# A change to a kernel

A Trainium2 kernel in Tile. Each change is traced through the code before it is run; then its result is given, and at the end why.

## The inputs

From the reference program:

~~~python
D_MODEL = 1024
BATCH = 1
SEQ = 256
DEPTH = 2
MIX_WIDTH = D_MODEL
N_HEADS = 8
QK_NOPE_DIM = 64
QK_ROPE_DIM = 32
V_HEAD_DIM = 64
Q_LORA_RANK = 384
KV_LORA_RANK = 256
ATTN_WIDTH = N_HEADS * V_HEAD_DIM
ROPE_THETA = 10000.0
Q_BLOCK = 128
CONV_WIDTH = MIX_WIDTH - ATTN_WIDTH
CONV_GROUPS = 8
CONV_K = 3
PROJ_SPLITS = (Q_LORA_RANK, KV_LORA_RANK, QK_ROPE_DIM, CONV_WIDTH, CONV_WIDTH, CONV_WIDTH)
PROJ_WIDTH = sum(PROJ_SPLITS)
D_FF = 2816
FFN_RESIDUAL = 0.5
N_MOD = 9
EPS = 1e-6
kernel_name = "hybrid_mla_shortconv_macaron_adaln"
_drawn_inputs = setup_inputs
def setup_inputs(seed: int = 0) -> dict:
    key = jax.random.key(seed)
    ks = iter(jax.random.split(key, 32))
    L, D = DEPTH, D_MODEL
    def nrm(shape, scale):
        return jax.random.normal(next(ks), shape, jnp.float32) * scale
    def gain(shape):
        return 1.0 + nrm(shape, 0.05)
    x = nrm((BATCH, SEQ, D), 1.0)
    c = nrm((BATCH, D), 1.0)
    offset = jax.random.randint(next(ks), (BATCH, 1), 0, 4096, dtype=jnp.int32)
    positions = offset + jnp.arange(SEQ, dtype=jnp.int32)[None, :]
    return {
        "x": x, "c": c, "positions": positions,
        "w_ada": nrm((L, D, N_MOD * D), 0.3 * D ** -0.5),
        "b_ada": nrm((L, N_MOD * D), 0.01),
        "ffn1_norm": gain((L, D)),
        "ffn1_w_gu": nrm((L, D, 2 * D_FF), D ** -0.5),
        "ffn1_w_down": nrm((L, D_FF, D), D_FF ** -0.5),
        "mix_norm": gain((L, D)),
        "w_in": nrm((L, D, PROJ_WIDTH), D ** -0.5),
        "q_a_norm": gain((L, Q_LORA_RANK)),
        "w_uq": nrm((L, Q_LORA_RANK, N_HEADS * (QK_NOPE_DIM + QK_ROPE_DIM)), Q_LORA_RANK ** -0.5),
        "kv_a_norm": gain((L, KV_LORA_RANK)),
        "w_ukv": nrm((L, KV_LORA_RANK, N_HEADS * (QK_NOPE_DIM + V_HEAD_DIM)), KV_LORA_RANK ** -0.5),
        "conv_w": nrm((L, CONV_K, CONV_WIDTH), CONV_K ** -0.5),
        "attn_out_norm": gain((L, ATTN_WIDTH)),
        "conv_out_norm": gain((L, CONV_WIDTH)),
        "w_o": nrm((L, MIX_WIDTH, D), MIX_WIDTH ** -0.5),
        "ffn2_norm": gain((L, D)),
        "ffn2_w_gu": nrm((L, D, 2 * D_FF), D ** -0.5),
        "ffn2_w_down": nrm((L, D_FF, D), D_FF ** -0.5),
        "final_norm": gain((D,)),
    }
def setup_inputs(seed=0):
    import zlib
    import numpy as np
    out = dict(_drawn_inputs(seed))
    spreads = {}
    factors = {'q_a_norm': 2.984, 'ffn2_norm': 2.702}
    for name, (base, spread) in spreads.items():
        noise = np.random.default_rng([zlib.crc32(name.encode()), seed]).standard_normal(out[name].shape)
        drawn = base * np.exp(spread * noise) if base else spread * noise
        out[name] = __import__('jax').numpy.asarray(drawn.astype(out[name].dtype))
    for name, factor in factors.items():
        out[name] = (out[name] * factor).astype(out[name].dtype)
    return out
~~~

## The kernel

This version passes the check below. Parts that the changes do not touch are left out, as marked.

~~~python
import math
from contextlib import ExitStack
from fractions import Fraction
import numpy as np
import concourse.bass as bass
import concourse.tile as tile
from concourse import mybir
from concourse._compat import with_exitstack
F32 = mybir.dt.float32
F32R = mybir.dt.float32r
I32 = mybir.dt.int32
AF = mybir.ActivationFunctionType
ALU = mybir.AluOpType
AX = mybir.AxisListType
P = 128
L = 2
D = 1024
S = 256
KD = D // P
FF = 2816
NJ = FF // P
H = 8
QR = 384
KVR = 256
AW = 512
CW = 512
# ... lines 27 to 32 stand in the diff
ADA_ORDER = [(0, m * 8 + i) for i in range(8) for m in (1, 0)]
for _l in range(L):
    for _g in ((2, 4), (3,), (5, 7), (6,)):
        ADA_ORDER += [(_l, m * 8 + i) for i in range(8) for m in _g]
    _n = _l + 1 < L
    ADA_ORDER += [(l, m * 8 + i) for i in range(8) for l, m in ((_l, 8), (_l + 1, 1))[:1 + _n]]
    ADA_ORDER += [(_l + 1, i) for i in range(8)] if _n else []
SM_L = NA + 8 * 3 + 3 + 2 + 12 + 4 + 4
C_MASK = 0
C_ID = 384
C_W = 512
O_FREQ = L * SM_L + 8
O_SGN = O_FREQ + 1
O_HPI = O_FREQ + 2
O_EPS = O_FREQ + 3
SM_W = O_FREQ + 4
# ... lines 49 to 76 left out
def _const_cols():
    r = np.arange(P)
    c = np.zeros((P, 4), np.float32)
    c[:, 0] = np.array(INV_FREQ, np.float32)[r // 8]
    c[:, 1] = -1.0
    c[:, 2] = np.float32(math.pi / 2)
    c[:, 3] = EPS
    return c
@with_exitstack
def trunk(ctx: ExitStack, tc, x_d, c_d, pos_d, small_d, cst_d, ada_d, gu1_d, dn1_d, win_d, up_d, wo_d, gu2_d, dn2_d, out_d):
    nc = tc.nc
    one = ctx.enter_context(tc.tile_pool(name="one", bufs=1))
    wp = ctx.enter_context(tc.tile_pool(name="wp", bufs=3))
# ... lines 90 to 96 stand in the diff
        return f"{s}_{uid[0]}"
    def f32(ap):
        return ap.bitcast(F32)
    def ps_tile():
        return psp.tile([P, 2, 512], F32, tag="ps", name=nm("ps"))
    def work(shape, tag, bufs=2, dt=F32):
        return wk.tile(shape, dt, tag=tag, name=nm(tag), bufs=bufs)
    x = one.tile([P, KD, S], F32, name="x")
    cb = one.tile([P, D], F32, name="cb")
    small = one.tile([P, SM_W], F32, name="small")
    cst = one.tile([P, C_W], F32, name="cst")
    uH = one.tile([P, KD, S + 2], F32R, name="uH")
    uL = one.tile([P, KD, S], F32R, name="uL")
    ones = one.tile([P, P], F32, name="ones")
    tq = one.tile([P, S], F32, name="tq")
    tk = one.tile([P, S], F32, name="tk")
    pi = one.tile([P, 32], I32, name="pi")
    c1 = one.tile([1, D], F32, tag="aH", name="c1")
# ... lines 115 to 120 stand in the diff
    def sm(l, off, n=1):
        return small[:, l * SM_L + off:l * SM_L + off + n]
    O_N = {0: NA, 1: NA + 8, 2: NA + 16}
    O_QN, O_KVN, O_CW, O_AN, O_CN = NA + 24, NA + 27, NA + 29, NA + 41, NA + 45
    mods = [one.tile([P, NA], F32, name=f"mod{l}") for l in range(L)]
# ... lines 126 to 156 stand in the diff
        stream += [(gu1_d[l, j], CH, 2, WHOLE * P if l == 0 and j < 8 else 0) for j in range(NJ)]
        stream += [(dn1_d[l, j], CH, 2) for j in range(11)]
        up = [(up_d[l, :, a:a + n], n, 2) for a, n in ((0, CH), (CH, 1536), (CH + 1536, 768), (CH + 2304, 768))]
        wi = [(win_d[l, j], CH, 2) for j in range(9)]
        stream += wi[0:3] + up[0:2] + wi[3:4] + up[2:3] + wi[4:5] + up[3:4] + wi[5:9]
# ... lines 162 to 259 stand in the diff
        nc.scalar.activation(dH, src, AF.Copy, scale=scale)
    def lo_of(dL, dH, src, scale=None):
        if scale is None:
            nc.vector.tensor_tensor(dL, src, f32(dH), ALU.subtract)
        else:
            nc.vector.scalar_tensor_tensor(dL, src, scale, f32(dH), ALU.mult, ALU.subtract)
    class Pre:
        def __init__(self, l, sub):
            self.l, self.sub = l, sub
            self.gs = work([P, 8], "gs", 2)
            self.stat = Stat(D)
# ... lines 271 to 449 stand in the diff
        ckv, cq, conv, V, K = mf[:, 0:2], mf[:, 2:5], mf[:, 5:9], mf[:, 9:13], mf[:, 13:21]
        attn = mf[:, 0:4]
        ckvH, ckvL, cqH, cqL = mr[:, 0:2], mr[:, 2:4], mr[:, 4:7], mr[:, 7:10]
        atH, atL, cvH, cvL = mr[:, 0:4], mr[:, 10:14], mr[:, 14:18], mr[:, 18:22]
        Vv = V.rearrange("p a b -> p (a b)")
        ident = cst[:, C_ID:C_ID + P]
# ... lines 456 to 555 stand in the diff
            ps = ps_tile()
            for e in range(2):
# ... lines 558 to 602 stand in the diff
            for e in range(2):
# ... lines 604 to 716 stand in the diff
                if m % 4 == 0:
                    w = chunk()
                for k in range(4):
# ... lines 720 to 741 stand in the diff
            return one.tile([P, 32], F32, name=nm("ro"))
        ang = w("cc", 3)
        do(nc.vector.tensor_copy, ang, pi)
        do(ts, ang, ang, small[:, O_FREQ:O_FREQ + 1], None, ALU.mult)
        def rnd(dst, src, f):
            do(ts, dst, src, f, MAGIC, ALU.mult, ALU.add)
            do(ts, dst, dst, MAGIC, None, ALU.subtract)
        def fma(dst, a, f, b):
            do(stt, dst, a, f, b, ALU.mult, ALU.add)
        k, n, r, tot = w("cc", 3), w("cv", 2), w("cv", 2), w("cy", 2)
        pp = _parts(TWO_PI, (9, 20))
        inv2pi = float(np.float32(float(1 / TWO_PI)))
        for i, e in enumerate((20, 9)):
            rnd(n, ang, 2.0 ** -e)
            fma(ang, n, -(2.0 ** e), ang)
            c = _centred(2 ** e)
            cp = _parts(c, (9, 20))
            rnd(k, n, float(np.float32(float(c / TWO_PI))))
            dst = tot if i == 0 else r
            do(ts, dst, n, cp[0], None, ALU.mult)
            fma(dst, k, -pp[0], dst)
            for q in range(1, 3):
                fma(dst, n, cp[q], dst)
                fma(dst, k, -pp[q], dst)
        do(nc.vector.tensor_tensor, tot, tot, r, ALU.add)
        qq = _parts(TWO_PI, (12, 27))
        def red(v):
            rnd(k, v, inv2pi)
            for q in qq:
                fma(v, k, -q, v)
        red(ang)
        do(nc.vector.tensor_tensor, tot, tot, ang, ALU.add)
        red(tot)
        do(ts, tot, tot, 3.1415925, -3.1415925, ALU.min, ALU.max)
# ... lines 776 to 784 stand in the diff
            for q, t in enumerate((0, 0, 1, 2)):
# ... lines 786 to 809 stand in the diff
        nc.sync.dma_start(out_d[:, m, :], y)
def _tiles(w):
    k, m = w.shape[-2:]
    w = w.reshape(w.shape[:-2] + (k // P, P, m // P, P))
    return np.swapaxes(w, -3, -2)
def _layout(a):
    g = {}
    g["x"] = np.ascontiguousarray(a["x"][0].T.reshape(KD, P, S).transpose(1, 0, 2))
    g["c"] = np.ascontiguousarray(a["c"])
    g["pos"] = np.ascontiguousarray(np.broadcast_to(a["positions"][0].reshape(8, 32), (16, 8, 32)).reshape(P, 32))
    cols = []
    for l in range(L):
        for name in ("b_ada", "ffn1_norm", "mix_norm", "ffn2_norm", "q_a_norm", "kv_a_norm"):
            cols.append(a[name][l].reshape(-1, P).T)
        for j in range(3):
            cols.append(a["conv_w"][l, j].reshape(-1, P).T)
        for name in ("attn_out_norm", "conv_out_norm"):
            cols.append(a[name][l].reshape(-1, P).T)
    cols.append(a["final_norm"].reshape(-1, P).T)
    cols.append(_const_cols())
# ... lines 830 to 843 left out
    kv, kpe, q = w[:, :, QR:QR + KVR], w[:, :, QR + KVR:QR + KVR + 32], w[:, :, :QR]
    sw = np.concatenate([kpe[:, :, 16:], kpe[:, :, :16]], axis=2)
    parts = [kv, q, sw, sw, kpe, kpe]
# ... lines 847 to 865 left out
def kernel(**inputs):
# ... lines 867 to 871 left out
    for name in _INS:
        arrays[f"in_{name}"] = g[name]
        args.append(nc.dram_tensor(f"in_{name}", g[name].shape, mybir.dt.from_np(g[name].dtype), kind="ExternalInput").ap())
# ... lines 875 to 880 left out
~~~

## The check

Each version is built for the chip and then run in the instruction-level simulator with its race detector on. The run must end, and the outputs must be finite and agree with the reference within bounds. A version can fail by a data race, a semaphore race, a deadlock, NaN or inf, wrong values, a read of memory that it has not written, or a refusal by the build. The simulator fills memory that was never written with NaN and refuses most reads of bytes that still belong to an earlier tile. Tile gives a tile its slot at its first write; tiles of one tag take their slots in the order in which the code first writes them, while other ready work may be reordered; a deadlock over slots is found when the kernel is built.

## Change 1, to the kernel above

~~~diff
--- before.py
+++ after.py
@@ -27,6 +27,9 @@
 EPS = 1e-6
 CH = 16 * P
 WHOLE = 4
+FIRST = 3000
+LOAD_LEAD, SPLIT_LEAD, ADA_LEAD, URGENT = 12000, 3000, 3000, 2000
+GU_SLACK, DN_SLACK, CV_SLACK = 3000, 4000, 3000
 NA = 72
 SCALE = 96.0 ** -0.5
 NEG = -1.0e30
@@ -90,7 +93,6 @@
     wk = ctx.enter_context(tc.tile_pool(name="wk", bufs=2))
     drp = ctx.enter_context(tc.tile_pool(name="drp", bufs=1, space=bass.MemoryType.DRAM))
     psp = ctx.enter_context(tc.tile_pool(name="psp", bufs=4, space=bass.MemoryType.PSUM))
-    ctx.enter_context(tc.manual_schedule())
     uid = [0]
     def nm(s):
         uid[0] += 1
@@ -115,6 +117,9 @@
     nc.sync.dma_start(c1, c_d)
     nc.sync.dma_start(small, small_d)
     nc.sync.dma_start(x[:, 0:4, :], x_d[:, 0:4, :])
+    tc.cur_priority = FIRST + 1
+    nc.sync.dma_start(x[:, 4:8, :], x_d[:, 4:8, :])
+    tc.cur_priority = 100
     nc.gpsimd.dma_start(pi, pos_d)
     nc.gpsimd.memset(ones, 1.0)
     nc.gpsimd.memset(tq[0:64, :], 1.0)
@@ -126,31 +131,33 @@
     ada_at = {k: i for i, k in enumerate(ADA_ORDER)}
     ada_pos = [0]
     ada_tiles = []
-    def ada_load(upto):
-        while len(ada_tiles) < min(upto, len(ADA_ORDER) // 2):
-            c = len(ada_tiles)
-            a = wk.tile([P, 2, D], F32, tag="ada", name=nm("ada"), bufs=2)
-            if c:
-                nc.sync.dma_start(a.rearrange("p a b -> p (a b)"), ada_d[c])
-            else:
-                nc.sync.dma_start(a[:, 0, :], ada_d[c, :, 0:D])
-                nc.sync.dma_start(x[:, 4:8, :], x_d[:, 4:8, :])
-                nc.sync.dma_start(a[:, 1, :], ada_d[c, :, D:])
-            ada_tiles.append(a)
-    def ada(n):
-        for _ in range(n):
+    def ada(upto):
+        while ada_pos[0] < upto:
             i = ada_pos[0]
-            if i >= len(ADA_ORDER):
-                break
             ada_pos[0] += 1
             l, t = ADA_ORDER[i]
-            ada_load(i // 2 + 1)
+            if i % 2 == 0:
+                a = wk.tile([P, 2, D], F32, tag="ada", name=nm("ada"), bufs=2)
+                ada_tiles.append(a)
+                p = tc.cur_priority
+                tc.cur_priority = p - LOAD_LEAD
+                if i:
+                    nc.sync.dma_start(a.rearrange("p a b -> p (a b)"), ada_d[i // 2])
+                else:
+                    for q in range(2):
+                        tc.cur_priority = FIRST + 2 * q
+                        nc.sync.dma_start(a[:, q, :], ada_d[0, :, q * D:(q + 1) * D])
+                tc.cur_priority = p
             a = ada_tiles[i // 2][:, i % 2, :]
             nc.vector.tensor_tensor_reduce(out=a, in0=a, in1=cb, scale=1.0, scalar=sm(l, t),
                                            op0=ALU.mult, op1=ALU.add, accum_out=mods[l][:, t:t + 1])
-        ada_load(ada_pos[0] // 2 + 1)
     def mod(l, m, i, n=1):
-        assert all(ada_at[l, m * 8 + q] < ada_pos[0] for q in range(i, i + n)), (l, m, i, ada_pos[0])
+        need = max(ada_at[l, m * 8 + q] for q in range(i, i + n)) + 1
+        if need > ada_pos[0]:
+            p = tc.cur_priority
+            tc.cur_priority = p - ADA_LEAD
+            ada(need)
+            tc.cur_priority = p
         return mods[l][:, m * 8 + i:m * 8 + i + n]
     stream = []
     for l in range(L):
@@ -162,98 +169,69 @@
         stream += [(wo_d[l, j], CH, 2) for j in range(4)]
         stream += [(gu2_d[l, j], CH, 2) for j in range(NJ)]
         stream += [(dn2_d[l, j], CH, 2) for j in range(11)]
-    raws = []
-    parts = []
-    done = set()
     taken = [0]
-    def fetch(upto):
-        while len(raws) < min(upto, len(stream)):
-            raw = wp.tile([P, CH], F32, tag="raw", name=nm("raw"), bufs=3)
-            nc.sync.dma_start(raw[:, :stream[len(raws)][1]], stream[len(raws)][0])
-            raws.append(raw)
-    def split_next(limit):
-        i = len(parts)
-        if i >= min(limit, len(stream)) or (i >= 3 and i - 3 not in done):
-            return None
-        fetch(i + 1)
-        n, cuts = stream[i][1], stream[i][2]
+    def chunk():
+        i = taken[0]
+        taken[0] += 1
+        src, n, cuts = stream[i][:3]
         z0 = stream[i][3] if len(stream[i]) > 3 else 0
+        raw = wp.tile([P, CH], F32, tag="raw", name=nm("raw"), bufs=3)
         hi = wp.tile([P, CH], F32R, tag="hi", name=nm("hi"), bufs=3)
         lo = wp.tile([P, CH], F32R, tag="lo", name=nm("lo"), bufs=3)
-        raw = raws[i]
-        parts.append((hi, lo))
+        due(-LOAD_LEAD)
+        nc.sync.dma_start(raw[:, :n], src)
         c = (n - z0) // cuts
-        zs = [slice(z0 + q * c, z0 + (q + 1) * c) for q in range(cuts)]
-        def sub(z):
+        for q in range(cuts):
+            z = slice(z0 + q * c, z0 + (q + 1) * c)
+            due(c / 128 * 322 * q - SPLIT_LEAD)
+            nc.scalar.activation(hi[:, z], raw[:, z], AF.Copy)
             nc.vector.tensor_tensor(lo[:, z], raw[:, z], f32(hi[:, z]), ALU.subtract)
-        def hi_():
-            for z in zs:
-                nc.scalar.activation(hi[:, z], raw[:, z], AF.Copy)
-        return [hi_] + [lambda z=z: sub(z) for z in zs]
-    def chunk(ahead=True):
-        i = taken[0]
-        taken[0] += 1
-        assert len(parts) > i
-        if ahead:
-            fetch(min(i + 4, len(parts) + 3))
-        return parts[i]
-    def finish():
-        done.add(taken[0] - 1)
-    jobs = []
-    def run(fs):
-        for f in fs or []:
-            f()
-    def job(*stages):
-        jobs.append(list(stages))
-    def step(*more):
-        live = jobs + [list(m) for m in more if m]
-        jobs.clear()
-        while live:
-            for j in live:
-                j.pop(0)()
-            live = [j for j in live if j]
+        return raw, hi, lo
+    clock = [20000.0]
+    def due(t):
+        tc.cur_priority = int(clock[0] + t)
+    def mm(dst, a, b, **kw):
+        due(0)
+        nc.tensor.matmul(dst, a, b, **kw)
+        clock[0] += math.prod(b.shape[1:]) * (1.67 if b.dtype == F32 else 0.42)
     def mm3(dst, w, t, aH, aL, first, last, ext=0):
-        hi, lo = w
+        hi, lo = w[-2:]
         n = S + ext
         wh = hi[:, t * P:(t + 1) * P]
         wl = lo[:, t * P:(t + 1) * P]
-        nc.tensor.matmul(dst[:, :n], wh, aH[:, :n], start=first, stop=False, skip_group_check=True)
-        nc.tensor.matmul(dst[:, :S], wh, aL, start=False, stop=False, skip_group_check=True)
-        nc.tensor.matmul(dst[:, :n], wl, aH[:, :n], start=False, stop=last, skip_group_check=True)
+        mm(dst[:, :n], wh, aH[:, :n], start=first, stop=False, skip_group_check=True)
+        mm(dst[:, :S], wh, aL, start=False, stop=False, skip_group_check=True)
+        mm(dst[:, :n], wl, aH[:, :n], start=False, stop=last, skip_group_check=True)
     class Stat:
         def __init__(self, n):
             self.acc = None
             self.n = n
-            self.sq = []
-        def square(self, src):
+        def add(self, src):
             t = work([P, S], "sq" if self.acc else "acc", 3)
             nc.scalar.activation(t, src, AF.Square)
             if self.acc is None:
                 self.acc = t
             else:
-                self.sq.append(t)
-        def add(self):
-            for t in self.sq:
                 nc.vector.tensor_tensor(self.acc, self.acc, t, ALU.add)
-            self.sq = []
         def sums(self, ps, first, last):
-            nc.tensor.matmul(ps, ones, self.acc, start=first, stop=last)
-        def rstd(self, r, ps=None):
+            mm(ps, ones, self.acc, start=first, stop=last)
+        def rstd(self, r, ps=None, then=None):
             more = ps is not None
             if not more:
                 ps = ps_tile()[:, 0, :S]
             self.sums(ps, not more, True)
+            due(-URGENT)
             y = work([P, S], "rs_y", 1)
             me = work([P, S], "rs_me", 1)
             a = work([P, S], "rs_a", 1)
-            def guess():
-                nc.scalar.activation(y, ps, AF.Abs_reciprocal_sqrt, scale=1.0 / self.n, bias=small[:, O_EPS:O_EPS + 1])
-                nc.scalar.activation(me, ps, AF.Identity, scale=1.0 / self.n, bias=small[:, O_EPS:O_EPS + 1])
-            def newton():
-                nc.vector.scalar_tensor_tensor(a, y, -0.5, y, ALU.mult, ALU.mult)
-                nc.vector.tensor_tensor(a, a, me, ALU.mult)
-                nc.vector.scalar_tensor_tensor(r, a, 1.5, y, ALU.add, ALU.mult)
-            return [guess, newton]
+            eps = small[:, O_EPS:O_EPS + 1]
+            nc.scalar.activation(y, ps, AF.Abs_reciprocal_sqrt, scale=1.0 / self.n, bias=eps)
+            nc.scalar.activation(me, ps, AF.Identity, scale=1.0 / self.n, bias=eps)
+            if then is not None:
+                warm(y[:, 0:1], then)
+            nc.vector.scalar_tensor_tensor(a, y, -0.5, y, ALU.mult, ALU.mult)
+            nc.vector.tensor_tensor(a, a, me, ALU.mult)
+            nc.vector.scalar_tensor_tensor(r, a, 1.5, y, ALU.add, ALU.mult)
     def warm(src, func):
         nc.scalar.activation(work([P, 1], "warm", 2), src, func)
     def hi_of(dH, src, scale=1.0):
@@ -271,179 +249,123 @@
         def shift(self, k, n=1):
             return mod(self.l, 3 * self.sub, k, n)
         def scale(self, k):
-            nc.vector.scalar_tensor_tensor(self.gs[:, k:k + 1], mod(self.l, 3 * self.sub + 1, k), 1.0,
+            g = self.gs[:, k:k + 1]
+            nc.vector.scalar_tensor_tensor(g, mod(self.l, 3 * self.sub + 1, k), 1.0,
                                            sm(self.l, O_N[self.sub] + k), ALU.add, ALU.mult)
+            return g
         def shifts(self):
             hcol = uH[:, :, S:S + 1].squeeze(2)
             lcol = uH[:, :, S + 1:S + 2].squeeze(2)
-            nc.scalar.activation(hcol, self.shift(0, KD), AF.Copy)
-            nc.vector.tensor_tensor(lcol, self.shift(0, KD), f32(hcol), ALU.subtract)
-        def stages(self, ks):
-            def hi():
-                for k in ks:
-                    self.scale(k)
-                    hi_of(uH[:, k, :S], x[:, k, :], self.gs[:, k:k + 1])
-                for k in ks:
-                    self.stat.square(x[:, k, :])
-            def lo():
-                for k in ks:
-                    lo_of(uL[:, k, :], uH[:, k, :S], x[:, k, :], self.gs[:, k:k + 1])
-                self.stat.add()
-                if KD - 3 in ks:
-                    self.shifts()
-            return [hi, lo]
+            sh = self.shift(0, KD)
+            nc.scalar.activation(hcol, sh, AF.Copy)
+            nc.vector.tensor_tensor(lcol, sh, f32(hcol), ALU.subtract)
+        def put(self, k):
+            g = self.scale(k)
+            hi_of(uH[:, k, :S], x[:, k, :], g)
+            lo_of(uL[:, k, :], uH[:, k, :S], x[:, k, :], g)
+            self.stat.add(x[:, k, :])
     def residual(src, m, l, sub, f):
         g = work([P, 1], "gate", 4)
         nc.vector.tensor_scalar(g, mod(l, 3 * sub + 2, m), 1.0, f, ALU.add, ALU.mult)
         nc.vector.scalar_tensor_tensor(x[:, m, :], src, g, x[:, m, :], ALU.mult, ALU.add)
-    def ffn(l, sub, pre, nxt, n_gu, n_dn, first=False):
-        step()
-        def start(j, pg, pu, r):
+    def ffn(l, sub, pre, nxt, first=False):
+        def evac(j, pg, pu, r):
             sg = work([P, S], "cc", 3)
             if first:
                 nc.scalar.activation(sg, pg, AF.Silu)
-                return lambda: nc.vector.tensor_tensor(sg, pu, sg, ALU.mult), sg
-            b = work([P, 2], "gb", 2)
-            nc.vector.tensor_reduce(b, pg[:, :, S:S + 2], AX.X, ALU.add)
-            g2 = work([P, 2, S], "g2", 2)
-            nc.vector.tensor_tensor(g2, pg[:, :, :S], r.unsqueeze(1).to_broadcast([P, 2, S]), ALU.mult)
-            nc.scalar.activation(sg, g2[:, 0, :], AF.Silu, bias=b[:, 0:1])
-            return (lambda: nc.vector.scalar_tensor_tensor(sg, g2[:, 1, :], b[:, 1:2], sg, ALU.add, ALU.mult)), sg
-        def evac(e, n_ada, sp):
-            sp = sp or [lambda: None] * 3
-            sp[0]()
-            if e is None:
-                ada(n_ada)
-                run(sp[1:])
-                return
-            mul, sg = start(*e)
-            ada(n_ada)
-            sp[1]()
-            mul()
-            hi_of(aH[:, e[0], :], sg)
-            sp[2]()
-            lo_of(aL[:, e[0], :], aH[:, e[0], :], sg)
+                nc.vector.tensor_tensor(sg, pu, sg, ALU.mult)
+            else:
+                b = work([P, 2], "gb", 2)
+                nc.vector.tensor_reduce(b, pg[:, :, S:S + 2], AX.X, ALU.add)
+                g2 = work([P, 2, S], "g2", 2)
+                nc.vector.tensor_tensor(g2, pg[:, :, :S], r.unsqueeze(1).to_broadcast([P, 2, S]), ALU.mult)
+                nc.scalar.activation(sg, g2[:, 0, :], AF.Silu, bias=b[:, 0:1])
+                nc.vector.scalar_tensor_tensor(sg, g2[:, 1, :], b[:, 1:2], sg, ALU.add, ALU.mult)
+            hi_of(aH[:, j, :], sg)
+            lo_of(aL[:, j, :], aH[:, j, :], sg)
+            if j == NJ - 1:
+                warm(sg[:, 0:1], AF.Abs_reciprocal_sqrt)
         j0 = 0
-        todo = []
         if first:
             warm(ones[:, 0:1], AF.Silu)
-            ada_load(1)
-            fetch(1)
-            ada_load(2)
-            fetch(2)
             cp = ps_tile()
             for q in range(2):
                 nc.tensor.matmul(cp[:, q, :], ones[0:1, :], c1[:, q * 512:(q + 1) * 512], start=True, stop=True)
-            ro = rope()
+            for e in range(2):
+                nc.scalar.activation(cb[:, e * 512:(e + 1) * 512], cp[:, e, :], AF.Silu)
             r = work([P, S], "r", 1)
             st = ps_tile()
             for q in range(2):
                 a = one.tile([P, 4, S], F32, tag="aL", name=nm("sq"))
                 nc.scalar.activation(a, x[:, 4 * q:4 * q + 4, :], AF.Square)
-                if q == 0:
-                    for e in range(2):
-                        nc.scalar.activation(cb[:, e * 512:(e + 1) * 512], cp[:, e, :], AF.Silu)
-                    run(ro[:6])
-                    ro = ro[6:]
-                else:
-                    warm(ones[:, 0:1], AF.Abs_reciprocal_sqrt)
                 nc.vector.tensor_tensor(a[:, 0:2], a[:, 0:2], a[:, 2:4], ALU.add)
                 pre.stat.acc = work([P, S], "acc", 3)
                 nc.vector.tensor_tensor(pre.stat.acc, a[:, 0], a[:, 1], ALU.add)
                 if q == 0:
-                    ada(1)
-                    pre.stat.sums(st[:, 0, :S], True, False)
-            guess, newton = pre.stat.rstd(r, st[:, 0, :S])
-            ada(1)
-            guess()
-            newton()
+                    nc.tensor.matmul(st[:, 0, :S], ones, pre.stat.acc, start=True, stop=False)
+            warm(pre.stat.acc[:, 0:1], AF.Abs_reciprocal_sqrt)
+            pre.stat.rstd(r, st[:, 0, :S], AF.Silu)
             pts = [ps_tile() for _ in range(4)]
             for k in range(KD):
+                due(-URGENT)
+                gs, sh = pre.scale(k), pre.shift(k)
+                due(-URGENT)
                 xr = work([P, S], "nt", 2)
                 nc.vector.tensor_tensor(xr, x[:, k, :], r, ALU.mult)
-                if k:
-                    ada(2)
-                ada_load(k + 3)
-                fetch(k + 3)
-                pre.scale(k)
-                gs, sh = pre.gs[:, k:k + 1], pre.shift(k)
                 hf = work([P, S], "cc", 3)
                 nc.scalar.activation(hf, xr, AF.Identity, scale=gs, bias=sh)
                 nc.scalar.activation(uH[:, k, :S], xr, AF.Identity, scale=gs, bias=sh)
-                if k == 0:
-                    warm(ones[:, 0:1], AF.Silu)
-                sp = split_next(k + 1)
-                sp[0]()
                 lo_of(uL[:, k, :], uH[:, k, :S], hf)
-                sp[1]()
-                sp[2]()
-                raw = raws[k]
-                w = chunk(False)
+                w = chunk()
                 for j in range(8):
                     for h in range(2):
                         dst = pts[j // 2][:, h, (j % 2) * S:(j % 2 + 1) * S]
                         st, t = k == 0 and j % 2 == 0, 2 * j + h
                         if t < WHOLE:
-                            nc.tensor.matmul(dst, raw[:, t * P:(t + 1) * P], hf, start=st, stop=k == KD - 1,
-                                             skip_group_check=True)
+                            mm(dst, w[0][:, t * P:(t + 1) * P], hf, start=st, stop=k == KD - 1, skip_group_check=True)
                         else:
                             mm3(dst, w, t, uH[:, k, :], uL[:, k, :], st, k == KD - 1)
-                finish()
+            due(20000)
+            rope()
             nc.sync.dma_start(cst, cst_d)
-            for j in range(8):
-                z = slice((j % 2) * S, (j % 2 + 1) * S)
-                todo.append((j, pts[j // 2][:, 0, z], pts[j // 2][:, 1, z], None))
             j0 = 8
         aH = one.tile([P, NJ, S], F32R, tag="aH", name=nm("aH"))
         aL = one.tile([P, NJ, S], F32R, tag="aL", name=nm("aL"))
-        if first:
-            evac(todo.pop(0), 0, None)
-            evac(todo.pop(0), 0, split_next(taken[0] + 1))
-            run(split_next(taken[0] + 2))
+        for j in range(j0):
+            z = slice((j % 2) * S, (j % 2 + 1) * S)
+            due(GU_SLACK + 1000 * j)
+            evac(j, pts[j // 2][:, 0, z], pts[j // 2][:, 1, z], None)
         r = None
-        ada0 = ada_pos[0]
         for j in range(j0, NJ):
             w = chunk()
             pt = ps_tile()
             for k in range(KD):
                 for h in range(2):
                     mm3(pt[:, h, :], w, 2 * k + h, uH[:, k, :], uL[:, k, :], k == 0, k == KD - 1, 0 if first else 2)
-            n = ada0 + n_gu * (j - j0 + 1) // (NJ - j0) - ada_pos[0]
-            sp = split_next(taken[0] + 2)
-            evac(todo.pop(0) if todo else None, n, sp)
-            if len(todo) > 0:
-                evac(todo.pop(0), 0, None)
-            if first:
-                run(ro[:4])
-                ro = ro[4:]
-            finish()
             if r is None and not first:
                 r = work([P, S], "r", 1)
-                run(pre.stat.rstd(r))
-            todo.append((j, pt[:, 0, :S], pt[:, 1, :S], None) if first else (j, pt, None, r))
-        ada0 = ada_pos[0]
+                pre.stat.rstd(r, then=AF.Silu)
+            due(GU_SLACK)
+            if first:
+                evac(j, pt[:, 0, :S], pt[:, 1, :S], None)
+            else:
+                evac(j, pt, None, r)
         for t in range(KD * NJ):
             m, k = divmod(t, NJ)
             if t % 16 == 0:
                 w = chunk()
-                n = max(0, ada0 + n_dn * min(t // 16 + 1, 9) // 9 - ada_pos[0])
-                sp = split_next(taken[0] + 2) or [lambda: None] * 3
-                if t == 0:
-                    evac(todo.pop(0), n, sp)
-                    warm(small[:, O_EPS:O_EPS + 1], AF.Abs_reciprocal_sqrt)
-                else:
-                    step([sp[0], sp[1]], [lambda: ada(n)])
-            elif t % 16 == 8:
-                step([sp[2]] if t > 16 else None)
             if k == 0:
                 ps = ps_tile()[:, 0, :S]
             mm3(ps, w, t % 16, aH[:, k, :], aL[:, k, :], k == 0, k == NJ - 1)
-            if t % 16 == 15:
-                finish()
             if k == NJ - 1:
-                tail = nxt.stages([m]) if nxt is not None else [lambda m=m: fin.square(x[:, m, :]), fin.add]
-                job(lambda ps=ps, m=m: residual(ps, m, l, sub, 0.5), *tail)
-        step()
+                due(DN_SLACK if m < KD - 1 else -URGENT)
+                residual(ps, m, l, sub, 0.5)
+                if nxt is None:
+                    fin.add(x[:, m, :])
+                else:
+                    nxt.put(m)
+                    if m == 5:
+                        nxt.shifts()
     def mixer(l, pre, nxt):
         mf = one.tile([P, NJ, S], F32, tag="aH", name=nm("mf"))
         mr = one.tile([P, NJ, S], F32R, tag="aL", name=nm("mr"))
@@ -456,100 +378,87 @@
         mask = cst[:, C_MASK:C_MASK + 384]
         skv, sq_, scv, sat = Stat(KVR), Stat(QR), Stat(CW), Stat(AW)
         r = work([P, S], "r", 1)
-        def ahead():
-            return split_next(taken[0] + 2)
         def proj(pt, w, i):
             for k in range(KD):
                 mm3(pt[:, i, :], w, i * KD + k, uH[:, k, :], uL[:, k, :], k == 0, k == KD - 1, 2)
         def scaled(pt):
             b = work([P, 2], "pb", 4)
             g2 = work([P, 2, S], "g2", 2)
-            def f():
-                nc.vector.tensor_reduce(b, pt[:, :, S:S + 2], AX.X, ALU.add)
-                nc.vector.tensor_tensor(g2, pt[:, :, :S], r.unsqueeze(1).to_broadcast([P, 2, S]), ALU.mult)
-            return f, [(g2[:, i, :], b[:, i:i + 1]) for i in range(2)]
+            nc.vector.tensor_reduce(b, pt[:, :, S:S + 2], AX.X, ALU.add)
+            nc.vector.tensor_tensor(g2, pt[:, :, :S], r.unsqueeze(1).to_broadcast([P, 2, S]), ALU.mult)
+            return [(g2[:, i, :], b[:, i:i + 1]) for i in range(2)]
         def plain(dst, gb):
             nc.scalar.activation(dst, gb[0], AF.Identity, bias=gb[1])
         def normed(src, i, off, r_, dH, dL):
             n = work([P, S], "nt", 2)
-            return [lambda: nc.vector.scalar_tensor_tensor(n, src[:, i, :], sm(l, off + i), r_, ALU.mult, ALU.mult),
-                    lambda: hi_of(dH[:, i, :], n), lambda: lo_of(dL[:, i, :], dH[:, i, :], n)]
-        def both(a, b):
-            return [lambda f=f, g=g: (f(), g()) for f, g in zip(a, b)]
+            nc.vector.scalar_tensor_tensor(n, src[:, i, :], sm(l, off + i), r_, ALU.mult, ALU.mult)
+            hi_of(dH[:, i, :], n)
+            lo_of(dL[:, i, :], dH[:, i, :], n)
+        def q_latent(i, gb):
+            plain(cq[:, i, :], gb)
+            hi_of(cqH[:, i, :], cq[:, i, :], sm(l, O_QN + i))
+            lo_of(cqL[:, i, :], cqH[:, i, :], cq[:, i, :], sm(l, O_QN + i))
+            sq_.add(cq[:, i, :])
         w = chunk()
         pt = ps_tile()
         proj(pt, w, 0)
-        r_job = pre.stat.rstd(r)
+        pre.stat.rstd(r)
         proj(pt, w, 1)
-        finish()
-        step(ahead())
-        f, gb = scaled(pt)
-        def ckv_act(gb=gb):
-            for i in range(2):
-                plain(ckv[:, i, :], gb[i])
-            for i in range(2):
-                skv.square(ckv[:, i, :])
-        job(*r_job, f, ckv_act, skv.add)
+        due(-URGENT)
+        gb = scaled(pt)
+        for i in range(2):
+            plain(ckv[:, i, :], gb[i])
+            skv.add(ckv[:, i, :])
         w = chunk()
         pt = ps_tile()
         proj(pt, w, 0)
-        step(ahead())
         proj(pt, w, 1)
-        finish()
         rkv = work([P, S], "rh", 2)
-        kv_job = skv.rstd(rkv)
-        f, gb = scaled(pt)
-        def cq_act(i, gb):
-            plain(cq[:, i, :], gb)
-            sq_.square(cq[:, i, :])
-            hi_of(cqH[:, i, :], cq[:, i, :], sm(l, O_QN + i))
-        def cq_lo(i):
-            lo_of(cqL[:, i, :], cqH[:, i, :], cq[:, i, :], sm(l, O_QN + i))
-            sq_.add()
-        job(*kv_job, *both(normed(ckv, 0, O_KVN, rkv, ckvH, ckvL), normed(ckv, 1, O_KVN, rkv, ckvH, ckvL)))
-        job(f, lambda gb=gb: (cq_act(0, gb[0]), cq_act(1, gb[1])), lambda: (cq_lo(0), cq_lo(1)))
+        skv.rstd(rkv)
+        for i in range(2):
+            normed(ckv, i, O_KVN, rkv, ckvH, ckvL)
+        due(0)
+        gb = scaled(pt)
+        for i in range(2):
+            q_latent(i, gb[i])
         w = chunk()
         pt = ps_tile()
         proj(pt, w, 0)
-        step(ahead())
         proj(pt, w, 1)
-        finish()
-        f, gb = scaled(pt)
         kp = work([P, S], "cc", 3)
         kt = work([P, S], "cy", 2)
-        def kpe():
-            nc.vector.tensor_tensor(kt[64:128, :], kp[0:64, :], tk[0:64, :], ALU.mult)
-            nc.vector.tensor_tensor(kp[64:128, :], kp[64:128, :], tk[64:128, :], ALU.mult)
-            nc.vector.tensor_tensor(kt[64:128, :], kt[64:128, :], kp[64:128, :], ALU.add)
-        job(f, lambda gb=gb: (cq_act(2, gb[0]), plain(kp, gb[1])), lambda: cq_lo(2), kpe,
-            lambda: nc.scalar.activation(K[64:128, :, :], kt[64:128, :].unsqueeze(1).to_broadcast([64, H, S]), AF.Copy))
-        wu = chunk()
+        due(-URGENT)
+        gb = scaled(pt)
+        q_latent(2, gb[0])
+        plain(kp, gb[1])
+        nc.vector.tensor_tensor(kt[64:128, :], kp[0:64, :], tk[0:64, :], ALU.mult)
+        nc.vector.tensor_tensor(kp[64:128, :], kp[64:128, :], tk[64:128, :], ALU.mult)
+        nc.vector.tensor_tensor(kt[64:128, :], kt[64:128, :], kp[64:128, :], ALU.add)
+        nc.scalar.activation(K[64:128, :, :], kt[64:128, :].unsqueeze(1).to_broadcast([64, H, S]), AF.Copy)
+        wu = chunk()[1:]
         pn = ps_tile()
         for i in range(4):
             dst = pn[:, i // 2, (i % 2) * S:(i % 2 + 1) * S]
             for k in range(2):
                 mm3(dst, wu, 2 * i + k, ckvH[:, k, :], ckvL[:, k, :], k == 0, k == 1)
-        step(ahead())
+        due(-URGENT)
+        for e in range(2):
+            nc.scalar.activation(K[0:64, e::2, :], pn[64 * e:64 * e + 64].rearrange("p a (b s) -> p (a b) s", s=S),
+                                 AF.Copy)
         rq = work([P, S], "rh", 2)
         tqr = work([P, S], "tqr", 1)
-        q_job = sq_.rstd(rq)
-        job(*q_job, lambda: nc.vector.tensor_tensor(tqr, tq, rq, ALU.mult), lambda: warm(rq[:, 0:1], AF.Exp))
-        def k_evac():
-            for e in range(2):
-                nc.scalar.activation(K[0:64, e::2, :], pn[64 * e:64 * e + 64].rearrange("p a (b s) -> p (a b) s", s=S),
-                                     AF.Copy)
-        job(k_evac)
+        sq_.rstd(rq, then=AF.Exp)
+        nc.vector.tensor_tensor(tqr, tq, rq, ALU.mult)
         pv = ps_tile()
         for tb in range(2):
             z = slice(tb * P, (tb + 1) * P)
             for k in range(2):
                 vs = slice(1024 + k * 512, 1024 + (k + 1) * 512)
-                nc.tensor.matmul(pv[:, tb, :], ckvH[:, k, z], wu[0][:, vs], start=(k == 0), stop=False)
-                nc.tensor.matmul(pv[:, tb, :], ckvH[:, k, z], wu[1][:, vs], start=False, stop=False)
-                nc.tensor.matmul(pv[:, tb, :], ckvL[:, k, z], wu[0][:, vs], start=False, stop=(k == 1))
-        finish()
-        step()
-        job(lambda: nc.scalar.activation(Vv, pv.rearrange("p a b -> p (a b)"), AF.Copy))
+                mm(pv[:, tb, :], ckvH[:, k, z], wu[0][:, vs], start=(k == 0), stop=False)
+                mm(pv[:, tb, :], ckvH[:, k, z], wu[1][:, vs], start=False, stop=False)
+                mm(pv[:, tb, :], ckvL[:, k, z], wu[0][:, vs], start=False, stop=(k == 1))
+        due(0)
+        nc.scalar.activation(Vv, pv.rearrange("p a b -> p (a b)"), AF.Copy)
         hd = [dict() for _ in range(4)]
         SL = (slice(0, 128), slice(128, 384))
         def q_part(p, w, o):
@@ -558,45 +467,44 @@
                 for k in range(3):
                     mm3(ps[:, e, :], w, o + e * 3 + k, cqH[:, k, :], cqL[:, k, :], k == 0, k == 2)
             q = hd[p]["q"] = work([P, 2, S], "qh", 2)
-            return lambda: nc.vector.tensor_tensor(q, ps[:, :, :S], tqr.unsqueeze(1).to_broadcast([P, 2, S]), ALU.mult)
+            due(-URGENT)
+            nc.vector.tensor_tensor(q, ps[:, :, :S], tqr.unsqueeze(1).to_broadcast([P, 2, S]), ALU.mult)
         def s_part(p):
             d = hd[p]
             ps = d["ps"] = ps_tile()
             for e in range(2):
                 q = d["q"][:, e, :]
-                nc.tensor.matmul(ps[:, e, SL[0]], q[:, 0:128], K[:, 2 * p + e, 0:128], start=True, stop=True)
-                nc.tensor.matmul(ps[:, e, SL[1]], q[:, 128:256], K[:, 2 * p + e, :], start=True, stop=True,
-                                 skip_group_check=True)
+                mm(ps[:, e, SL[0]], q[:, 0:128], K[:, 2 * p + e, 0:128], start=True, stop=True)
+                mm(ps[:, e, SL[1]], q[:, 128:256], K[:, 2 * p + e, :], start=True, stop=True, skip_group_check=True)
             ex = d["e"] = work([P, 2, 384], "e", 2)
             mx = work([P, 4], "mx", 2)
             ls = work([P, 4], "ls", 2)
             eb = [(e, b, 2 * e + b) for e in range(2) for b in range(2)]
-            def top():
-                for e, b, i in eb:
-                    nc.vector.tensor_tensor_reduce(out=ex[:, e, SL[b]], in0=ps[:, e, SL[b]], in1=mask[:, SL[b]],
-                                                   scale=SCALE, scalar=-3.0e38, op0=ALU.add, op1=ALU.max,
-                                                   accum_out=mx[:, i:i + 1])
-                nc.vector.tensor_scalar(mx, mx, -1.0, None, ALU.mult)
-            def exps():
-                for e, b, i in eb:
-                    nc.scalar.activation(ex[:, e, SL[b]], ex[:, e, SL[b]], AF.Exp, bias=mx[:, i:i + 1],
-                                         accum_out=ls[:, i:i + 1])
-                if p == 3:
-                    warm(ls[:, 0:1], AF.Abs_reciprocal_sqrt)
-            def norm():
-                nc.vector.reciprocal(ls, ls)
-                for e, b, i in eb:
-                    nc.vector.tensor_scalar(ex[:, e, SL[b]], ex[:, e, SL[b]], ls[:, i:i + 1], None, ALU.mult)
-            return [top, exps, norm]
+            due(-URGENT)
+            for e, b, i in eb:
+                nc.vector.tensor_tensor_reduce(out=ex[:, e, SL[b]], in0=ps[:, e, SL[b]], in1=mask[:, SL[b]],
+                                               scale=SCALE, scalar=-3.0e38, op0=ALU.add, op1=ALU.max,
+                                               accum_out=mx[:, i:i + 1])
+            nc.vector.tensor_scalar(mx, mx, -1.0, None, ALU.mult)
+            for e, b, i in eb:
+                nc.scalar.activation(ex[:, e, SL[b]], ex[:, e, SL[b]], AF.Exp, bias=mx[:, i:i + 1],
+                                     accum_out=ls[:, i:i + 1])
+            if p == 3:
+                warm(ls[:, 0:1], AF.Abs_reciprocal_sqrt)
+            nc.vector.reciprocal(ls, ls)
+            for e, b, i in eb:
+                nc.vector.tensor_scalar(ex[:, e, SL[b]], ex[:, e, SL[b]], ls[:, i:i + 1], None, ALU.mult)
         def t_part(p):
             d = hd[p]
             ps = d["ps"]
             for e in range(2):
                 for b in range(3):
                     z = slice(b * P, (b + 1) * P)
+                    due(0)
                     nc.tensor.transpose(ps[:, e, z], d["e"][:, e, z], ident)
             pT = d["pT"] = work([P, 2, 384], "pT", 1)
-            return lambda: nc.scalar.activation(pT, ps[:, :, 0:384], AF.Copy)
+            due(-URGENT)
+            nc.scalar.activation(pT, ps[:, :, 0:384], AF.Copy)
         def av_part(p):
             d = hd[p]
             ps = d["ps"]
@@ -604,113 +512,65 @@
                 h = 2 * p + e
                 av = ps[64 * e:64 * e + 64, 0, :]
                 pT = d["pT"][:, e, :]
-                nc.tensor.matmul(av[:, 0:256], Vv[:, h * 64:(h + 1) * 64], pT[:, 0:256], start=True, stop=False,
-                                 skip_group_check=True)
-                nc.tensor.matmul(av[:, 128:256], Vv[:, 512 + h * 64:512 + (h + 1) * 64], pT[:, 256:384], start=False,
-                                 stop=True, skip_group_check=True)
-            def out():
-                nc.scalar.activation(attn[:, p, :], ps[:, 0, :S], AF.Copy)
-                sat.square(attn[:, p, :])
-            return [out, sat.add]
+                mm(av[:, 0:256], Vv[:, h * 64:(h + 1) * 64], pT[:, 0:256], start=True, stop=False, skip_group_check=True)
+                mm(av[:, 128:256], Vv[:, 512 + h * 64:512 + (h + 1) * 64], pT[:, 256:384], start=False, stop=True,
+                   skip_group_check=True)
+            due(0)
+            nc.scalar.activation(attn[:, p, :], ps[:, 0, :S], AF.Copy)
+            sat.add(attn[:, p, :])
         part = {}
-        def conv_job(n, gb):
+        def conv_step(n, gb):
             i, s = divmod(n, 3)
             if s == 0:
-                c_ = part[i] = work([P, S], "cc", 3)
-                return [lambda: plain(c_, gb)]
-            if s == 1:
-                c_ = part[i]
+                part[i] = work([P, S], "cc", 3)
+                plain(part[i], gb)
+            elif s == 1:
                 cp = work([P, S + 2], "cpad", 2)
-                y = part[i] = work([P, S], "cy", 2)
+                y = work([P, S], "cy", 2)
                 wc = [sm(l, O_CW + 4 * q + i) for q in range(3)]
                 nc.gpsimd.memset(cp[:, 0:2], 0.0)
-                def fir():
-                    nc.vector.scalar_tensor_tensor(y, cp[:, 1:S + 1], wc[1], y, ALU.mult, ALU.add)
-                    nc.vector.scalar_tensor_tensor(y, cp[:, 2:S + 2], wc[2], y, ALU.mult, ALU.add)
-                return [lambda: None,
-                        lambda: nc.vector.scalar_tensor_tensor(cp[:, 2:], gb[0], gb[1], c_, ALU.add, ALU.mult),
-                        lambda: nc.scalar.activation(y, cp[:, 0:S], AF.Copy, scale=wc[0]), fir]
-            y = part[i]
-            return [lambda: nc.vector.scalar_tensor_tensor(conv[:, i, :], gb[0], gb[1], y, ALU.add, ALU.mult),
-                    lambda: scv.square(conv[:, i, :]), scv.add]
+                nc.vector.scalar_tensor_tensor(cp[:, 2:], gb[0], gb[1], part[i], ALU.add, ALU.mult)
+                nc.scalar.activation(y, cp[:, 0:S], AF.Copy, scale=wc[0])
+                nc.vector.scalar_tensor_tensor(y, cp[:, 1:S + 1], wc[1], y, ALU.mult, ALU.add)
+                nc.vector.scalar_tensor_tensor(y, cp[:, 2:S + 2], wc[2], y, ALU.mult, ALU.add)
+                part[i] = y
+            else:
+                nc.vector.scalar_tensor_tensor(conv[:, i, :], gb[0], gb[1], part[i], ALU.add, ALU.mult)
+                scv.add(conv[:, i, :])
         cn = [0]
-        def conv_done(pt):
-            f, gb = scaled(pt)
-            a = conv_job(cn[0], gb[0])
-            b = conv_job(cn[0] + 1, gb[1])
-            if cn[0] % 3 == 1:
-                b = [lambda: None] * 4 + b
-            cn[0] += 2
-            merged = []
-            for q in range(max(len(a), len(b))):
-                merged += [[x_[q] for x_ in (a, b) if q < len(x_)]]
-            job(f, *[lambda fs=fs: run(fs) for fs in merged])
-        def ada2():
-            return [lambda: ada(1), lambda: ada(1)] if l == 0 else None
         def conv2(mid=None):
             w = chunk()
             pt = ps_tile()
             proj(pt, w, 0)
-            step(ahead(), ada2())
             if mid is not None:
                 mid()
             proj(pt, w, 1)
-            finish()
-            conv_done(pt)
-        def q_unit(p, w, o):
-            f = q_part(p, w, o)
-            step()
-            job(f)
+            due(CV_SLACK)
+            for gb in scaled(pt):
+                conv_step(cn[0], gb)
+                cn[0] += 1
+        def head_norm(stat, src, off, dH, dL):
+            r_ = work([P, S], "rh", 2)
+            stat.rstd(r_)
+            for i in range(4):
+                normed(src, i, off, r_, dH, dL)
         wq = chunk()
-        q_unit(0, wq, 0)
-        q_unit(1, wq, 6)
-        finish()
-        step(ahead())
-        s0 = s_part(0)
-        job(*s0)
+        q_part(0, wq, 0)
+        q_part(1, wq, 6)
+        s_part(0)
         conv2()
         for p in range(4):
-            f = t_part(p)
-            step()
-            job(f)
+            t_part(p)
             if p == 3:
                 break
-            s1 = s_part(p + 1)
-            step()
-            job(*s1)
-            o = av_part(p)
-            step()
-            job(*o)
+            s_part(p + 1)
+            av_part(p)
             if p < 2:
                 w = chunk()
-                q_unit(p + 2, w, 0)
-                finish()
-                step(ahead())
+                q_part(p + 2, w, 0)
             conv2()
-        def last_av():
-            o = av_part(3)
-            step()
-            job(*o)
-        conv2(last_av)
-        rat = work([P, S], "rh", 2)
-        rcv = work([P, S], "rh", 2)
-        def head_norm(r_, src, off, dH, dL):
-            st = [normed(src, i, off, r_, dH, dL) for i in range(2)]
-            out = both(*st)
-            st = [normed(src, i, off, r_, dH, dL) for i in range(2, 4)]
-            return out + both(*st)
-        def at_mm():
-            a_job = sat.rstd(rat)
-            job(*a_job, *head_norm(rat, attn, O_AN, atH, atL))
-        w = chunk()
-        pt = ps_tile()
-        step(ahead(), ada2())
-        proj(pt, w, 0)
-        at_mm()
-        step()
-        proj(pt, w, 1)
-        finish()
-        conv_done(pt)
+        conv2(lambda: av_part(3))
+        conv2(lambda: head_norm(sat, attn, O_AN, atH, atL))
         acc = [ps_tile(), ps_tile()]
         for half, (zH, zL) in enumerate(((atH, atL), (cvH, cvL))):
             for m in range(KD):
@@ -720,22 +580,18 @@
                     dst = acc[m // 4][:, (m % 4) // 2, (m % 2) * S:(m % 2 + 1) * S]
                     mm3(dst, w, (m % 4) * 4 + k, zH[:, k, :], zL[:, k, :],
                         half == 0 and k == 0 and m % 2 == 0, half == 1 and k == 3)
-                if m % 4 == 3:
-                    finish()
-                step(ahead())
                 if half == 0 and m == 3:
-                    c_job = scv.rstd(rcv)
-                    job(*c_job, *head_norm(rcv, conv, O_CN, cvH, cvL))
+                    head_norm(scv, conv, O_CN, cvH, cvL)
                 if half == 1 and m % 2 == 1:
-                    def res(m=m, a=acc[m // 4][:, (m % 4) // 2, :]):
-                        residual(a[:, 0:S], m - 1, l, 1, 1.0)
-                        residual(a[:, S:2 * S], m, l, 1, 1.0)
-                    job(res, *nxt.stages([m - 1, m]))
-        step()
+                    due(-URGENT)
+                    for q in (m - 1, m):
+                        residual(acc[m // 4][:, (m % 4) // 2, (q % 2) * S:(q % 2 + 1) * S], q, l, 1, 1.0)
+                        nxt.put(q)
+                    if m == 5:
+                        nxt.shifts()
     def rope():
-        ops = []
         def do(f, *a):
-            ops.append(lambda: f(*a))
+            f(*a)
         ts = nc.vector.tensor_scalar
         stt = nc.vector.scalar_tensor_tensor
         def w(tag, bufs):
@@ -776,9 +632,9 @@
         do(stt, ang, tot, -1.0, tot, ALU.mult, ALU.max)
         tr = one.tile([P, 3, 32], F32, name="tr")
         sc = drp.tile([3, P, 32], F32, name="sc")
-        ops.append(lambda: nc.scalar.activation(tr[:, 0, :], ang, AF.Sin, bias=small[:, O_HPI:O_HPI + 1], scale=-1.0))
-        ops.append(lambda: nc.scalar.activation(tr[:, 1, :], tot, AF.Sin, scale=small[:, O_SGN:O_SGN + 1]))
-        ops.append(lambda: nc.scalar.activation(tr[:, 2, :], tot, AF.Sin))
+        nc.scalar.activation(tr[:, 0, :], ang, AF.Sin, bias=small[:, O_HPI:O_HPI + 1], scale=-1.0)
+        nc.scalar.activation(tr[:, 1, :], tot, AF.Sin, scale=small[:, O_SGN:O_SGN + 1])
+        nc.scalar.activation(tr[:, 2, :], tot, AF.Sin)
         def spread():
             nc.gpsimd.dma_start(sc.rearrange("c p i -> p c i"), tr)
             v = sc.rearrange("c (f b) i -> c f (b i)", b=8)
@@ -786,24 +642,17 @@
                 nc.gpsimd.dma_start(tq[64 + 16 * q:80 + 16 * q, :], v[t])
             for q, t in enumerate((1, 2, 1, 2, 0, 0, 0, 0)):
                 nc.gpsimd.dma_start(tk[16 * q:16 * q + 16, :], v[t])
-        ops.append(spread)
-        return ops
+        spread()
     fin = Stat(D)
     pre = Pre(0, 0)
     for l in range(L):
         p1, p2 = Pre(l, 1), Pre(l, 2)
-        if l == 0:
-            ffn(l, 0, pre, p1, 24, 12, first=True)
-        else:
-            ffn(l, 0, pre, p1, 22, 14)
+        ffn(l, 0, pre, p1, first=l == 0)
         mixer(l, p1, p2)
         pre = Pre(l + 1, 0) if l + 1 < L else None
-        if l == 0:
-            ffn(l, 2, p2, pre, 24, 12)
-        else:
-            ffn(l, 2, p2, pre, 8, 0)
+        ffn(l, 2, p2, pre)
     r = work([P, S], "r", 1)
-    run(fin.rstd(r))
+    fin.rstd(r)
     for m in range(KD):
         y = work([P, S], "cc", 3)
         nc.vector.scalar_tensor_tensor(y, x[:, m, :], small[:, L * SM_L + m:L * SM_L + m + 1], r, ALU.mult, ALU.mult)
~~~

### Trace

1. Hunk by hunk. Constants: integer priority leads. Pools: `manual_schedule()` goes, so instructions are now placed by `tc.cur_priority`. Inputs: the `x[:, 4:8, :]` load moves up beside `x[:, 0:4, :]`. `ada`: loading and reducing become one function on tag `ada` (2 slots), and `mod` calls it on demand. `chunk`: one function loads and splits on tags `raw`, `hi`, `lo` (3 each). `mm` and `due`: a matmul clock sets priorities. `Stat`: `square` and `add` merge, and `rstd` runs at once. `Pre`: `put(k)` replaces the stages. `ffn`, `mixer`: the job lists become straight code on tags `ps` (4), `acc`, `cc`, `rh`, `qh`, `pT`, `aH`, `aL`. `rope`: `do` runs immediately. The driver loses its ada counts.

2. Stream order. Does each `chunk()` get the piece its consumer expects? First ffn: 8 chunks by k, then j=8..21, 22 in all, then 176/16 = 11 for down. Mixer stream: wi0-2, up0, up1, wi3, up2, wi4, up3, wi5-8. Code: three projections, `wu`, `wq`, conv2 (wi3); p=0 takes up2 and wi4; p=1 takes up3 and wi5; p=2 takes wi6; the two closing conv2 calls take wi7 and wi8. Then `if m % 4 == 0` takes 4 of wo. The six conv2 calls give 12 units for `divmod(n, 3)`, which is 4 parts of 3. The counts agree. `hi, lo = w[-2:]` serves both the triple and `chunk()[1:]`; `w[0]` in the first ffn is raw, and in `pv` `wu[0]` is hi after the slice.

3. Split coverage. For l=0, j<8, z0 = 512 and c = 768, so hi covers 512..2047. Blocks t<4 use `w[0]`, raw columns 0..511. No unwritten hi or lo column is read. `up` pieces of 1536 and 768 columns hold 12 and 6 blocks, which is what `q_part` takes at offsets 0, 6 and 0.

4. Ada. Are any of the 144 columns missing, or is one read early? `mod` computes `need` and runs `ada(need)` before returning the slice, so the writes precede the reads in code. `cb` is written before the first `pre.scale(0)`. For i=0 both halves of the tile are loaded; for even i>0 one load fills it. An odd stop, such as need=1, leaves tile 0 live, and the next call finishes `ada_tiles[0][:, 1, :]` before tile 1 is written. At most one tile is unfinished against 2 slots. The last column asked for is (1, 64+7), position 143, inside the 72 tiles.

5. Slots and deadlock. Could removal of the manual order starve a tag? First writes of a tag keep code order. The earliest instruction in code not yet placed therefore has all its producers placed, and finds a slot if code-order liveness fits `bufs`. What remains is to count liveness.
 - `ps`, 4: in the first ffn cp, st, pts0, pts1 fill it; pts2 and pts3 follow cp (read by the Silu into `cb`) and st (read in `rstd`), both earlier in code. The eight `evac` calls read pts before the next tile is written.
 - Mixer: s0 and s1 are live, then `av_part(0)` ends s0 before `q_part(2)`. The closing conv2 calls hold pt plus s3, then pt plus the statistics tile. For wo, acc0 is written, then the `scv` statistics tile, then acc1 at m=4: three at most.
 - `acc`, 3: the `pre.stat` accumulator ends at its `rstd` before `skv` starts; `skv` ends before `sq_`; then sat and scv: two.

6. Remaining tags. `cc`: one hf per k; conv's `part[i]` lives from unit 3i to 3i+1. `cy`: kt is finished before conv; y lives from 3i+1 to 3i+2. `qh`, 2: q0 and q1 are consumed by `s_part(0)` and `s_part(1)` before q2. `pT`, 1: consumed in `av_part(p)` before `t_part(p+1)`. `rs_*`, 1: `rstd` bodies never nest. `r`, 1: the mixer's last use is the last conv2, before the next ffn's write. `aL`: the two square buffers, then aL, each finished first. `aH`: c1 is read by the cp matmuls before `evac(0)`; mf is dead before ffn2's first `hi_of(aH...)`. No tag exceeds its count, so no slot cycle follows. SBUF tags keep their shapes and counts.

7. PSUM bits under reordering. The sharpest question: pts banks hold two groups, j even with start at k=0, j odd without. If an odd matmul ran before the even start, the start would clear its bits; the Trainium skill's PSUM page says `first_mm` clears the whole 2 KiB bank on the quadrants written. Operands: j=2,3 use t=4..7, all in cut 0; j=4 uses t=8,9 in cut 0 and j=5 t=10,11 in cut 1; j=6,7 lie in cut 1. The odd one never becomes ready before the even one, and `due(0)` rises with the clock, 107 units per 256-column `F32R` matmul. Two TensorE accesses to one bank of a tile also keep queue order, and the same skill page says that PSUM writes land in issue order.

8. The same question for `pn`: i=0 and i=1 share a bank, both with start at their k=0. i=1's start before i=0's k=1 would destroy a partial sum, and `ckvH[:, 0]` is indeed made before `ckvH[:, 1]`. Same-bank TensorE queue order holds i=0's six matmuls in front; besides, `normed` for both i precedes, in code, the third projection and the `wu` chunk. wo: m even starts, m odd follows, from the same hi cut and the same zH; closed likewise. `s_part` gives single matmuls with nothing left to accumulate. `av_part` uses partitions 0-63 and 64-127, separate quadrants.

9. Reads of shift columns. `proj` and later ffns read `uH[:, k, S:S+2]`. The first ffn uses ext 0. `nxt.shifts()` runs at m==5 in the down loop, and in wo at half 1, m=5, which is odd, so it is reached. All matmuls reading the old uH stand earlier in code, so the overwrite waits. `pt[:, :, S:S+2]` is written by the first and third matmuls of `mm3`.

10. Aliases in mr and mf: atH overlays ckvH and ckvL, attn overlays ckv and cq. `av_part(0)` and `head_norm` follow `pv`, `pn` and every `q_latent` in code; cqH and cqL (4:10) do not meet atH (0:4) or atL (10:14). Overlap tracking orders them.

11. Warm-up activations. `warm(sg[:, 0:1], Abs_reciprocal_sqrt)` reads a product of up and silu, which would need an exact zero to give inf; `ls` is read before the reciprocal and is positive; y and acc are positive. Their result tiles are never read. `rope` keeps its operations in order; `tr`, `sc`, `tq` and `tk` pass through tracked tiles, and `cst` is loaded before the mixer reads it.

12. Weighing. No certain fault appears. The riskiest new access is the freely scheduled matmuls of interleaved groups in one PSUM bank (`pts`, `pn`, `acc`), closed by rising `due(0)` priorities and same-bank queue order; next is slot pressure, closed by the counts in steps 5 and 6. The forecast is that the version builds and agrees with the reference.

Verdict before the run: it passes the check (chance of passing: 85 in 100).

### Result

The version passed the check.

## Why change 1 passed

A near version read memory that it had not written, or went out of bounds:

~~~text
RuntimeError: Attempt to read data for sbuf tensor x_69 (id: 6) accessed memory that's uninitialized
~~~

From that version to this one:

~~~diff
--- before.py
+++ after.py
@@ -28,4 +28,5 @@
 CH = 16 * P
 WHOLE = 4
+FIRST = 3000
 LOAD_LEAD, SPLIT_LEAD, ADA_LEAD, URGENT = 12000, 3000, 3000, 2000
 GU_SLACK, DN_SLACK, CV_SLACK = 3000, 4000, 3000
@@ -117,4 +118,7 @@
     nc.sync.dma_start(small, small_d)
     nc.sync.dma_start(x[:, 0:4, :], x_d[:, 0:4, :])
+    tc.cur_priority = FIRST + 1
+    nc.sync.dma_start(x[:, 4:8, :], x_d[:, 4:8, :])
+    tc.cur_priority = 100
     nc.gpsimd.dma_start(pi, pos_d)
     nc.gpsimd.memset(ones, 1.0)
@@ -141,7 +145,7 @@
                     nc.sync.dma_start(a.rearrange("p a b -> p (a b)"), ada_d[i // 2])
                 else:
-                    nc.sync.dma_start(a[:, 0, :], ada_d[0, :, 0:D])
-                    nc.sync.dma_start(x[:, 4:8, :], x_d[:, 4:8, :])
-                    nc.sync.dma_start(a[:, 1, :], ada_d[0, :, D:])
+                    for q in range(2):
+                        tc.cur_priority = FIRST + 2 * q
+                        nc.sync.dma_start(a[:, q, :], ada_d[0, :, q * D:(q + 1) * D])
                 tc.cur_priority = p
             a = ada_tiles[i // 2][:, i % 2, :]
~~~

The easiest place to break is the second half of `x`. In the first ffn, `nc.scalar.activation(a, x[:, 4 * q:4 * q + 4, :], AF.Square)` with q=1 reads `x[:, 4:8, :]`. In the passing kernel that half was loaded inside `ada_load`, and `ada_load(1)` stood before those squares. The change drops that call: `ada` now runs only from `mod`, first through `pre.scale(k)` with k=0, which comes after both squares.

The near version left the `x[:, 4:8, :]` load inside `ada`. In code order the read then came before the write. Tile derives dependencies from the order in which the code writes accesses, so the load could only be held behind the read. `LOAD_LEAD` could not reverse that. The message names `x_69` as uninitialized. It does not name the reader; in code, only the q=1 square reads that half before `ada` first runs.

This version issues `nc.sync.dma_start(x[:, 4:8, :], x_d[:, 4:8, :])` beside the first half, before any reader, so the square depends on it. `FIRST + 1` only sets its place between the two `ada_d[0]` halves, at `FIRST` and `FIRST + 2`. The deciding rule, that a producer must precede its reader in code, comes from the code and from Tile's dependency tracking; the message agrees with it.

The trace in hindsight. The pass was forecast without its main risk: step 1 notes that the `x[:, 4:8, :]` load "moves up", and no later step asks who reads that half first. Step 12 ranks interleaved PSUM groups as riskiest, while the near run broke on `x`. Recounting upholds 144 ada columns, six `conv2` calls with 12 units, and z0 = 512 with c = 768. The result settles the slot-deadlock doubt of steps 5 and 6 for the build, and the PSUM-order doubt of steps 7 and 8 for the simulated schedule; neither was run on a chip. Steps 7 and 8 are carried by same-bank TensorE queue order, as step 8 says; the PSUM skill page says that PSUM writes land in issue order.

To carry over. When loads move into a helper called on demand, find the first reader in code of every buffer that helper fills: a raised priority cannot put a load ahead of a reader written before it.
